# A change to a kernel

A Trainium2 kernel in Tile for eight cores. Each change is traced through the code before it is run; then its result is given, and at the end why.

## The inputs

From the reference program:

~~~python
D_MODEL = 1024
BATCH = 1
SEQ = 1024
DEPTH = 1
N_MIXERS = 4
HEAD_DIM = 64
N_Q_HEADS = D_MODEL // HEAD_DIM
N_KV_HEADS = 4
GQA_GROUP = N_Q_HEADS // N_KV_HEADS
ATTN_Q_DIM = N_Q_HEADS * HEAD_DIM
ATTN_KV_DIM = N_KV_HEADS * HEAD_DIM
ATTN_IN_DIM = ATTN_Q_DIM + 2 * ATTN_KV_DIM
SWA_WINDOW = 128
SWA_BLOCK = 128
MOBA_BLOCK = 256
MOBA_TOP_K = 3
MOBA_Q_CHUNK = 64
GLA_HEADS = 4
GLA_KEY_DIM = D_MODEL // (2 * GLA_HEADS)
GLA_VAL_DIM = D_MODEL // GLA_HEADS
GLA_GATE_RANK = 16
GLA_GATE_TEMP = 16.0
GLA_IN_DIM = 2 * GLA_HEADS * GLA_KEY_DIM + 2 * GLA_HEADS * GLA_VAL_DIM + GLA_GATE_RANK
HGRN_EXPAND = 128
HGRN_HEADS = D_MODEL // HGRN_EXPAND
HGRN_KEY_DIM = HGRN_EXPAND
HGRN_VAL_DIM = D_MODEL // HGRN_HEADS
HGRN_IN_DIM = 4 * D_MODEL
LIN_CHUNK = 64
D_FF = ((8 * D_MODEL + 3 * 256 - 1) // (3 * 256)) * 256
RMS_EPS = 1e-6
kernel_name = 'hybrid_swa_moba_gla_hgrn2_trunk'
_drawn_inputs = setup_float32
def setup_float32(seed: int = 0) -> dict:
    key = jax.random.key(0)
    ks = jax.random.split(key, 20)
    n_a, n_b, n_c, n_d = [(DEPTH - kind + N_MIXERS - 1) // N_MIXERS for kind in range(N_MIXERS)]
    def normal(k, shape):
        return jax.random.normal(k, shape, jnp.float32)
    def dense(k, shape, fan_in):
        return normal(k, shape) * (fan_in ** -0.5)
    def gain(k, shape):
        return 1.0 + 0.02 * normal(k, shape)
    return {
        'x': normal(ks[0], (BATCH, SEQ, D_MODEL)),
        'norm_mix': gain(ks[1], (DEPTH, D_MODEL)),
        'norm_ffn': gain(ks[2], (DEPTH, D_MODEL)),
        'swa_w_in': dense(ks[3], (n_a, D_MODEL, ATTN_IN_DIM), D_MODEL),
        'swa_sinks': 0.5 * normal(ks[4], (n_a, N_Q_HEADS)),
        'swa_w_out': dense(ks[5], (n_a, ATTN_Q_DIM, D_MODEL), ATTN_Q_DIM),
        'moba_w_in': dense(ks[6], (n_b, D_MODEL, ATTN_IN_DIM), D_MODEL),
        'moba_w_out': dense(ks[7], (n_b, ATTN_Q_DIM, D_MODEL), ATTN_Q_DIM),
        'gla_w_in': dense(ks[8], (n_c, D_MODEL, GLA_IN_DIM), D_MODEL),
        'gla_w_decay_up': dense(ks[9], (n_c, GLA_GATE_RANK, GLA_HEADS * GLA_KEY_DIM), GLA_GATE_RANK),
        'gla_b_decay': 0.1 * normal(ks[10], (n_c, GLA_HEADS * GLA_KEY_DIM)),
        'gla_out_norm': gain(ks[11], (n_c, GLA_VAL_DIM)),
        'gla_w_out': dense(ks[12], (n_c, GLA_HEADS * GLA_VAL_DIM, D_MODEL), GLA_HEADS * GLA_VAL_DIM),
        'hgrn_w_in': dense(ks[13], (n_d, D_MODEL, HGRN_IN_DIM), D_MODEL),
        'hgrn_lb_logits': 0.5 * normal(ks[14], (DEPTH, HGRN_HEADS * HGRN_KEY_DIM)),
        'hgrn_out_norm': gain(ks[15], (n_d, HGRN_VAL_DIM)),
        'hgrn_w_out': dense(ks[16], (n_d, HGRN_HEADS * HGRN_VAL_DIM, D_MODEL), HGRN_HEADS * HGRN_VAL_DIM),
        'ffn_w_gate_up': dense(ks[17], (DEPTH, D_MODEL, 2 * D_FF), D_MODEL),
        'ffn_w_down': dense(ks[18], (DEPTH, D_FF, D_MODEL), D_FF),
        'final_norm': gain(ks[19], (D_MODEL,)),
    }
def setup_float32(seed=0):
    import zlib
    import numpy as np
    out = dict(_drawn_inputs(seed))
    spreads = {}
    factors = {'norm_mix': 5.393, 'norm_ffn': 3.905, 'final_norm': 22.731, 'swa_sinks': 33.859}
    for name, (base, spread) in spreads.items():
        noise = np.random.default_rng([zlib.crc32(name.encode()), seed]).standard_normal(out[name].shape)
        drawn = base * np.exp(spread * noise) if base else spread * noise
        out[name] = __import__('jax').numpy.asarray(drawn.astype(out[name].dtype))
    for name, factor in factors.items():
        out[name] = (out[name] * factor).astype(out[name].dtype)
    return out
def setup_inputs():
    return {k: jnp.asarray(v).astype(jnp.bfloat16) for k, v in setup_float32(0).items()}
~~~

## The kernel

This version passes the check below.

~~~python
import functools
import concourse.bass as bass
from concourse import mybir
from concourse.kernels.custom_comms.operand import DstId, remote_transfer
from concourse.libnrt import (
    TRN2_NUM_CORES_PER_NODE,
    PhysicalAddress,
    get_dma_mask_from_physical,
    logical_to_physical_core_id,
)
from concourse.masks import make_identity
NODE = TRN2_NUM_CORES_PER_NODE
BF = mybir.dt.bfloat16
F16 = mybir.dt.float16
F32 = mybir.dt.float32
ALU = mybir.AluOpType
ACTF = mybir.ActivationFunctionType
ENG = mybir.EngineType
N_CORES = 8
TOK = 128
D = 1024
KD = D // 128
N_HEADS = 16
FH = 1408
NF = FH // 128
EPS = 1e-6
BIG = 1.0e30
SLOPES = [2.0 ** (-8.0 * (h + 1) / N_HEADS) for h in range(N_HEADS)]
GROUPS = [(0, 4), (4, 7), (7, 11)]
def input_shard_spec():
    return {
        "x": (None, ("core_a", "core_b", "hbm"), None),
        "ffn_w_down": (None, "hbm", None),
    }
@functools.cache
def _phys(node_id_4):
    return [
        logical_to_physical_core_id(lg, node_id_4, trn_type="TRN2")
        for lg in range(NODE)
    ]
def _mask(src, dst):
    return get_dma_mask_from_physical(src, dst)
def _n(mask):
    return bin(mask).count("1")
class _Arm:
    def __init__(self, arm):
        self.rank = arm.logical % N_CORES
        ph = _phys(arm.node_id_4 & 1)
        base = arm.logical - self.rank
        self.ph = [ph[base + r] for r in range(N_CORES)]
    def mask(self, src, dst):
        return _mask(self.ph[src], self.ph[dst])
    def send(self, cc, sem, dst_rank, dst, src):
        pa = PhysicalAddress.from_phys(self.ph[dst_rank])
        cc.remote_dma_fused(
            [
                remote_transfer(
                    dst_ids=[DstId(rid=pa.rid, pnc=pa.pnc)],
                    dma_engine_mask=self.mask(self.rank, dst_rank),
                    remote_sem=sem.sem,
                    src=src,
                    dst=dst,
                )
            ]
        )
def kernel(tc, ins, outs):
    nc = tc.nc
    with (
        tc.sbuf_pool(name="const", bufs=1) as cp,
        tc.sbuf_pool(name="work", bufs=3) as wp,
        tc.psum_pool(name="ps", bufs=1) as ps,
    ):
        with tc.manual_schedule():
            _kernel(tc, nc, ins, outs, cp, wp, ps)
SCHEDULE = """
P1:DVE A1:ACT q0:PE P2:DVE A2:ACT tab:ACT P3:DVE P4:DVE qe0:DVE xt0:PE q1:PE ev0a:DVE
ev0b:ACT snk:DVE K0o:PE qe1:ACT K0p:PE K1o:PE ke0:ACT ke1:ACT K1p:PE s0:PE ke2:ACT s1:PE
r0a:DVE ke3:ACT Voa:PE r0b:DVE x0a:ACT Vob:PE r1a:DVE x0b:ACT s2:PE r1b:DVE q2:PE
x1a:ACT r2a:DVE n0:DVE x1b:ACT d0:DVE r2b:DVE Vpa:PE x2a:ACT qe2:DVE s3:PE x2b:ACT
n1:DVE d1:DVE Vpb:PE r3a:DVE T0:PE r3b:DVE ve:ACT T1:PE s4:PE n2:DVE e0:DVE x3a:ACT
q3:PE d2:POOL x3b:ACT r4a:DVE e1:ACT r4b:DVE p0:PE n3:DVE x4a:ACT s5:PE qe3:DVE T2:PE
o0:DVE x4b:ACT d3:DVE s6:PE p1:PE r5a:DVE e2:ACT w0:PE r5b:DVE o1:ACT n4:DVE T3:PE
x5a:ACT d4:DVE s7:PE r6a:DVE x5b:ACT p2:PE w1:PE r6b:DVE e3:ACT n5:DVE d5:DVE T4:PE
o2:ACT r7a:DVE x6a:ACT T5:PE e4:DVE p3:PE x6b:ACT w2:PE o3:DVE x7a:ACT r7b:DVE p4:PE
e5:ACT n6:DVE w3:PE d6:DVE o4:DVE x7b:ACT T6:PE p5:PE n7:DVE e6:ACT w4:PE d7:DVE o5:DVE
T7:PE p6:PE e7:ACT tab2:ACT w5:PE o6:DVE p7:PE w6:PE o7:DVE w7:PE
"""
def _kernel(tc, nc, ins, outs, cp, wp, ps):
    sync_dep = mybir.DependencyInfo(
        mybir.DependencyClass.Sync, mybir.DependencyReason.DATA
    )
    def bank(tag, shape, dt=F32):
        bufs = 2 if tag in ("s", "pT") else 1
        return ps.tile(shape, dt, tag=tag, name=tag, bufs=bufs)
    xp_sb = cp.tile([128, D], BF, name="xp_sb")
    h2p = cp.tile([128, KD, TOK], BF, name="h2p")
    prt_o = cp.tile([128, D], BF, name="prt_o")
    prt_e = cp.tile([128, D], BF, name="prt_e")
    fin = [cp.tile([128, D + 2], BF, name=f"fin{r}") for r in range(1, N_CORES)]
    x_sb = cp.tile([128, D], BF, name="x_sb")
    nw = cp.tile([16, 128], BF, name="nw")
    sink_b = cp.tile([128, N_HEADS], BF, name="sink_b")
    wf = cp.tile([128, D], BF, name="wf")
    win = ins["swa_w_in"][0].rearrange("(k p) c -> p k c", p=128)
    wk = cp.tile([128, KD, 256], BF, name="wk")
    wv = cp.tile([128, KD, 256], BF, name="wv")
    wq = [cp.tile([128, KD, 256], BF, name=f"wq{i}", tag=f"wq{i}") for i in range(4)]
    issued = []
    def load(out, in_, window=4, eng=None):
        d = (eng or nc.sync).dma_start(out=out, in_=in_)
        if len(issued) >= window and eng is None:
            tc.add_manual_dep(
                d.ins, issued[-window].ins.name, sync_dep, reason="window"
            )
        issued.append(d)
        return d
    load(x_sb[:], ins["x"][0])
    def load_in(t, c, js=(0, 1), window=4):
        for j in js:
            k4 = slice(4 * j, 4 * j + 4)
            load(t[:, k4], win[:, k4, c : c + 256], window)
    load_in(wq[0], 0, (0,))
    nc.sync.dma_start(
        out=nw[0:8, :], in_=ins["norm_mix"][0].rearrange("(k p) -> k p", p=128)
    )
    nc.sync.dma_start(
        out=nw[8:16, :], in_=ins["norm_ffn"][0].rearrange("(k p) -> k p", p=128)
    )
    load_in(wq[0], 0, (1,))
    load_in(wq[1], 256, window=3)
    load_in(wk, 1024)
    nc.sync.dma_start(
        out=sink_b[:], in_=ins["swa_sinks"][0].partition_broadcast(128)
    )
    load_in(wv, 1280)
    load_in(wq[2], 512)
    load_in(wq[3], 768)
    pid = nc.sync.partition_id()
    half = nc.sync.snap((pid % 2) * FH)
    wov = ins["swa_w_out"][0].rearrange("(q j p) c -> p q j c", p=64, j=4)
    wo = [cp.tile([128, 4, D], BF, name=f"wo{P}") for P in range(2)]
    for P in range(2):
        for e in range(2):
            load(wo[P][64 * e : 64 * e + 64], wov[:, 2 * P + e])
    gu = ins["ffn_w_gate_up"][0].rearrange("(k p) c -> p k c", p=128)
    wg, wu = [], []
    for gi, (a, b) in enumerate(GROUPS):
        n = (b - a) * 128
        tg = [cp.tile([128, 4, n], BF, name=f"wg{gi}_{j}") for j in range(2)]
        tu = [cp.tile([128, 4, n], BF, name=f"wu{gi}_{j}") for j in range(2)]
        for tl, base in ((tg, 0), (tu, 2 * FH)):
            for j in range(2):
                src = gu[:, 4 * j : 4 * j + 4, bass.ds(half + base + a * 128, n)]
                if gi == 2 and tl is tu and j == 1:
                    late_up = (tl[j][:], src)
                else:
                    load(tl[j][:], src, window=3)
        wg.append(tg)
        wu.append(tu)
    dist = cp.tile([128, 256], F32, name="dist")
    nc.gpsimd.iota(
        dist[:],
        pattern=[[-1, 256]],
        base=128,
        channel_multiplier=1,
        allow_small_or_imprecise_dtypes=True,
    )
    junk = cp.tile([128, D], BF, name="junk")
    wrm = cp.tile([128, 512], BF, name="wrm")
    eps_c = cp.tile([128, 1], F32, name="eps_c")
    nc.vector.memset(eps_c[:], EPS)
    warm = cp.tile([128, 1], F32, name="warm")
    ones = cp.tile([128, 128], BF, name="ones")
    nc.vector.memset(ones[:], 1.0)
    def table(func):
        nc.scalar.activation(warm[:], eps_c[:], func)
    def sqrt(out, sumsq, bias=None):
        nc.scalar.activation(
            out, sumsq, ACTF.Sqrt, scale=1.0 / D, bias=eps_c[:] if bias is None else bias
        )
    def rsqrt(out, sumsq, bias=None):
        sqrt(out, sumsq, bias)
        nc.vector.reciprocal(out, out)
    kT = cp.tile([128, 4, 256], F16, name="kT", tag="t2k2")
    table(ACTF.Sqrt)
    warm_ps = bank("o", [128, 512])
    def warm_pe(n):
        for _ in range(n):
            nc.tensor.matmul(
                warm_ps[:], wrm[:, 0:128], wrm[:], start=True, stop=True
            )
    ident = cp.tile([128, 128], BF, name="ident")
    ident_h = cp.tile([128, 128], F16, name="ident_h")
    own = dist[:, 128:256]
    nc.vector.tensor_scalar(ident[:], own, 0.0, None, ALU.is_equal)
    nc.vector.tensor_scalar(ident_h[:], own, 0.0, None, ALU.is_equal)
    nc.vector.memset(wrm[:], 0.0)
    warm_pe(4)
    for lo, pattern, mult, op in (
        (128, [[-1, 128]], 1, ALU.is_ge),
        (0, [[1, 128]], -1, ALU.is_gt),
    ):
        nc.gpsimd.affine_select(
            out=dist[:, lo : lo + 128],
            in_=dist[:, lo : lo + 128],
            pattern=pattern,
            compare_op=op,
            fill=BIG,
            base=0,
            channel_multiplier=mult,
        )
    for g in range(4):
        c = 64 * (1 - g % 2)
        nc.gpsimd.memset(kT[c : c + 64, g], 0.0)
    bias = cp.tile([128, N_HEADS, 257], F32, name="bias")
    def build_bias(h):
        if h % 2:
            nc.scalar.mul(bias[:, h, 0:256], dist[:], SLOPES[h])
        else:
            nc.vector.tensor_scalar(
                bias[:, h, 0:256], dist[:], SLOPES[h], None, ALU.mult
            )
    for h in range(11):
        build_bias(h)
    nsink = cp.tile([128, N_HEADS], F32, name="nsink")
    with tc.collective(
        replica_groups=[list(range(N_CORES))],
        shared_outs=[xp_sb[:], h2p[:], prt_o[:], prt_e[:]] + [f[:] for f in fin],
        sems=8 + N_CORES - 1,
    ) as cc:
        s_h2 = cc.sems[0]
        s_x = cc.sems[1]
        s_o = cc.sems[2:4]
        s_e = cc.sems[4:8]
        s_fin = cc.sems[8:]
        def switch(engine):
            for arm in tc.SwitchCoreId([engine], n=4 * NODE):
                yield _Arm(arm)
        for a in switch(ENG.Pool):
            if a.rank < N_CORES - 1:
                a.send(cc, s_x, a.rank + 1, xp_sb[:], x_sb[:])
            if a.rank:
                cc.wait_inc(s_x, _n(a.mask(a.rank - 1, a.rank)), acquire=[xp_sb[:]])
            else:
                nc.gpsimd.memset(xp_sb[:], 0.0)
        x1_ps = [None, None]
        def residual():
            for j in range(2):
                x1_ps[j] = bank("xb" if j else "xa", [128, 4, TOK])
                for m in range(4):
                    c = (4 * j + m) * 128
                    nc.tensor.matmul(
                        x1_ps[j][:, m],
                        x_sb[:, c : c + 128],
                        ident[:],
                        start=(m == 0),
                        stop=False,
                        skip_group_check=True,
                    )
        nwT_ps = bank("q", [128, 16], BF)
        nwT = cp.tile([128, 16], F32, name="nwT")
        ss = cp.tile([128, 3], F32, name="ss")
        rstd = cp.tile([128, 2], F32, name="rstd")
        xn = [cp.tile([128, D], F16, name=f"xn{b}", tag=f"t2k{b}") for b in range(2)]
        junk2 = cp.tile([128, 512], BF, name="junk2")
        def sumsq_act(src, c):
            nc.scalar.activation(
                junk[:, 0:512], src[:, 0:512], ACTF.Square, accum_out=ss[:, c : c + 1]
            )
        def sumsq_dve(src):
            nc.vector.tensor_tensor_reduce(
                out=junk2[:],
                in0=src[:, 512:1024],
                in1=src[:, 512:1024],
                scale=1.0,
                scalar=0.0,
                op0=ALU.mult,
                op1=ALU.add,
                accum_out=ss[:, 2:3],
            )
        def sumsq_add(c):
            nc.vector.tensor_tensor(
                ss[:, c : c + 1], ss[:, c : c + 1], ss[:, 2:3], ALU.add
            )
        sumsq_act(x_sb, 1)
        sumsq_dve(x_sb)
        sumsq_add(1)
        rsqrt(rstd[:, 1:2], ss[:, 1:2])
        nc.vector.tensor_scalar(xn[1][:], x_sb[:], rstd[:, 1:2], None, ALU.mult)
        for h in range(11, N_HEADS):
            build_bias(h)
        for a in switch(ENG.Pool):
            if a.rank == 0:
                nc.gpsimd.memset(bias[:, :, 0:128], BIG)
        for t in (prt_o, prt_e):
            nc.gpsimd.memset(t[:], 0.0)
        hT = cp.tile([128, KD, 256], F16, name="hT")
        def xtrans(b):
            t_ps = [
                bank(tag, [128, n, TOK], F16)
                for tag, n in zip(("s", "s") if b else ("s", "o"), (5, 3))
            ]
            for k in range(KD):
                nc.tensor.transpose(
                    t_ps[k // 5][:, k % 5],
                    xn[b][:, k * 128 : k * 128 + 128],
                    ident_h[:],
                )
            return t_ps
        def evac(b, t_ps, j):
            bs = slice(128 * b, 128 * b + 128)
            if j == 0:
                nc.vector.tensor_tensor(
                    hT[:, 0:5, bs],
                    t_ps[0][:],
                    nwT[:, 0:5].unsqueeze(2).to_broadcast([128, 5, TOK]),
                    ALU.mult,
                )
            else:
                for k in range(5, 8):
                    nc.scalar.mul(hT[:, k, bs], t_ps[1][:, k - 5], nwT[:, k : k + 1])
        residual()
        warm_pe(1)
        nc.tensor.transpose(nwT_ps[:], nw[:], ident[0:16, 0:16])
        nc.vector.tensor_copy(nwT[:], nwT_ps[:])
        warm_pe(1)
        to = xtrans(1)
        warm_pe(1)
        evac(1, to, 0)
        evac(1, to, 1)
        v = cp.tile([128, 2, 256], F16, name="v")
        qT = cp.tile([128, 8, TOK], F16, name="qT")
        k_ps = [None, None]
        v_ps = []
        def kproj(P, b):
            if k_ps[P] is None:
                k_ps[P] = bank("pT", [128, 256])
            bs = slice(128 * b, 128 * b + 128)
            for k in range(KD):
                nc.tensor.matmul(
                    k_ps[P][:, bs],
                    wk[:, k, P * 128 : P * 128 + 128],
                    hT[:, k, bs],
                    start=(k == 0),
                    stop=(k == KD - 1),
                )
        def kevac(g, copy):
            P, e = divmod(g, 2)
            r = slice(64 * e, 64 * e + 64)
            copy(kT[r, g], k_ps[P][r, :])
        def vproj(b, ks):
            if not v_ps:
                v_ps.append(bank("o", [128, 2, 256]))
            for k in ks:
                nc.tensor.matmul(
                    v_ps[0][:, b],
                    hT[:, k, 128 * b : 128 * b + 128],
                    wv[:, k],
                    start=(k == 0),
                    stop=(k == KD - 1),
                )
        def vevac(copy):
            copy(v[:], v_ps[0][:])
        st_q = {}
        def qproj(i):
            q_ps = bank("q", [128, 2, TOK])
            for c in range(2):
                P, j = divmod(2 * i + c, 4)
                for k in range(KD):
                    for e in range(2):
                        nc.tensor.matmul(
                            q_ps[64 * e : 64 * e + 64, c],
                            wq[2 * P + e][:, k, 64 * j : 64 * j + 64],
                            hT[:, k, 128:256],
                            start=(k == 0),
                            stop=(k == KD - 1),
                        )
            st_q[i] = q_ps
        def qevac(i, eng):
            o, q_ps = qT[:, 2 * i : 2 * i + 2], st_q.pop(i)
            if eng == "ACT":
                nc.scalar.mul(o, q_ps[:], -0.125)
            else:
                nc.vector.tensor_scalar(o, q_ps[:], -0.125, None, ALU.mult)
        ngm = cp.tile([128, N_HEADS], F32, name="ngm")
        den = cp.tile([128, N_HEADS], F32, name="den")
        oT = cp.tile([128, KD, TOK], F16, name="oT")
        st_s, st_p, st_r, st_d, st_tp, st_t, st_o = {}, {}, {}, {}, {}, {}, {}
        def scores(t):
            s_ps = bank("s", [128, 2, 256])
            for e in range(2):
                nc.tensor.matmul(
                    s_ps[:, e], qT[:, t], kT[:, 2 * (t // 4) + e], start=True, stop=True
                )
            st_s[t] = s_ps
        def head(t, e):
            P, j = divmod(t, 4)
            return 8 * P + 4 * e + j
        def rowmax(t, e):
            h = head(t, e)
            nc.vector.tensor_tensor_reduce(
                out=bias[:, h, 0:256],
                in0=st_s[t][:, e],
                in1=bias[:, h, 0:256],
                scale=1.0,
                scalar=nsink[:, h : h + 1],
                op0=ALU.add,
                op1=ALU.min,
                accum_out=ngm[:, h : h + 1],
            )
        def exps(t, e):
            h, c = head(t, e), 2 * t + e
            if e == 0:
                st_p[t] = wp.tile([128, 2, 257], F16, name="p_sb", bufs=4)
            nc.scalar.activation(
                st_p[t][:, e],
                bias[:, h],
                ACTF.Exp,
                bias=ngm[:, h : h + 1],
                scale=-1.0,
                accum_out=den[:, c : c + 1],
            )
        def recip(t):
            st_r[t] = wp.tile([128, 2], F32, name="rd")
            nc.vector.reciprocal(st_r[t][:], den[:, 2 * t : 2 * t + 2])
        def diag(t, eng):
            dg = wp.tile([128, 2, 128], F16, name="dg")
            for e in range(2):
                (nc.gpsimd if eng == "POOL" else nc.vector).tensor_scalar(
                    dg[:, e], ident_h[:], st_r[t][:, e : e + 1], None, ALU.mult
                )
            st_d[t] = dg
        def transp(t):
            pT_ps = bank("pT", [128, 2, 2, TOK])
            for e in range(2):
                for b in range(2):
                    nc.tensor.matmul(
                        pT_ps[:, e, b],
                        st_p[t][:, e, 128 * b : 128 * b + 128],
                        st_d[t][:, e],
                        start=True,
                        stop=True,
                    )
            st_tp[t] = pT_ps
        def tevac(t, copy):
            pT_ps = st_tp.pop(t)
            pT = wp.tile([128, 2, 2, TOK], F16, name="pT")
            copy(pT[:], pT_ps[:])
            st_t[t] = pT
        def pv(t):
            if t % 4 == 0:
                st_o[0] = bank("o", [128, 4, TOK])
            o_ps = st_o[0][:, t % 4]
            for b in range(2):
                for e in range(2):
                    g = 2 * (t // 4) + e
                    nc.tensor.matmul(
                        o_ps[64 * e : 64 * e + 64, :],
                        v[:, b, g * 64 : g * 64 + 64],
                        st_t[t][:, e, b],
                        start=(b == 0),
                        stop=(b == 1),
                    )
        def oevac(t, copy):
            copy(oT[:, t], st_o[0][:, t % 4])
        def outp(t):
            for m in range(KD):
                nc.tensor.matmul(
                    x1_ps[m // 4][:, m % 4],
                    wo[t // 4][:, t % 4, m * 128 : m * 128 + 128],
                    oT[:, t],
                    start=False,
                    stop=(t == 7),
                    skip_group_check=True,
                )
        copies = {"ACT": nc.scalar.copy, "DVE": nc.vector.tensor_copy}
        xt = {}
        def run(task, eng):
            op, arg = task[0], task[1:]
            if task == "xt0":
                xt[0] = xtrans(0)
            elif task in ("ev0a", "ev0b"):
                evac(0, xt[0], int(task == "ev0b"))
            elif task == "P1":
                sumsq_dve(xp_sb)
            elif task == "A1":
                sumsq_act(xp_sb, 0)
            elif task == "P2":
                sumsq_add(0)
            elif task == "A2":
                sqrt(rstd[:, 0:1], ss[:, 0:1])
            elif task == "P3":
                nc.vector.reciprocal(rstd[:, 0:1], rstd[:, 0:1])
            elif task == "P4":
                nc.vector.tensor_scalar(
                    xn[0][:], xp_sb[:], rstd[:, 0:1], None, ALU.mult
                )
            elif task == "snk":
                nc.vector.tensor_scalar(
                    bias[:, :, 256], sink_b[:], -1.0, None, ALU.mult
                )
                nc.vector.tensor_scalar(nsink[:], sink_b[:], -1.0, None, ALU.mult)
            elif task == "tab":
                table(ACTF.Exp)
            elif task == "tab2":
                table(ACTF.Sqrt)
            elif op == "K":
                kproj(int(arg[0]), int(arg[1] == "o"))
            elif op == "V":
                ks = range(4) if arg[1] == "a" else range(4, 8)
                vproj(int(arg[0] == "o"), ks)
            elif task == "ve":
                vevac(copies[eng])
            elif task[:2] == "qe":
                qevac(int(task[2]), eng)
            elif task[:2] == "ke":
                kevac(int(task[2]), copies[eng])
            elif op == "r":
                rowmax(int(arg[0]), int(arg[1] == "b"))
            elif op == "x":
                exps(int(arg[0]), int(arg[1] == "b"))
            elif op == "d":
                diag(int(arg), eng)
            elif op == "e":
                tevac(int(arg), copies[eng])
            elif op == "o":
                oevac(int(arg), copies[eng])
            else:
                {"q": qproj, "s": scores, "n": recip, "T": transp, "p": pv, "w": outp}[
                    op
                ](int(arg))
        for item in SCHEDULE.split():
            run(*item.split(":"))
        h2o = cp.tile([128, KD, TOK], BF, name="h2o", tag="t2k0")
        h2 = cp.tile([128, KD, TOK], BF, name="h2", tag="t2k1")
        x1b = cp.tile([128, KD, TOK], BF, name="x1b")
        sq = cp.tile([128, KD, TOK], BF, name="sq")
        for m in (4, 6):
            nc.vector.tensor_tensor(
                h2o[:, m : m + 2],
                x1_ps[1][:, m - 4 : m - 2],
                nwT[:, 8 + m : 10 + m].unsqueeze(2).to_broadcast([128, 2, TOK]),
                ALU.mult,
            )
        for m in range(4):
            nc.scalar.mul(h2o[:, m], x1_ps[0][:, m], nwT[:, 8 + m : 9 + m])
        for j in range(2):
            nc.scalar.activation(sq[:, 4 * j : 4 * j + 4], x1_ps[j][:], ACTF.Square)
        def proj(hT, w, tag, n, k_outer=False):
            acc = bank(tag, [128, n, TOK])
            order = (
                [(f, k) for k in (0, 4, 5, 1, 6, 7, 2, 3) for f in range(n)]
                if k_outer
                else [(f, k) for f in range(n) for k in range(KD)]
            )
            for f, k in order:
                nc.tensor.matmul(
                    acc[:, f],
                    w[k // 4][:, k % 4, f * 128 : f * 128 + 128],
                    hT[:, k],
                    start=(k == 0 and (f == 0 or not k_outer)),
                    stop=(k == KD - 1),
                    skip_group_check=True,
                )
            return acc
        acts = [
            cp.tile([128, 2 * (b - a), TOK], BF, name=f"act{gi}")
            for gi, (a, b) in enumerate(GROUPS)
        ]
        def put_act(gi, partner, sg, u):
            n = GROUPS[gi][1] - GROUPS[gi][0]
            nc.vector.tensor_tensor(
                acts[gi][:, bass.ds(slot[n][partner], n)], sg[:], u, ALU.mult
            )
        rstd2 = cp.tile([128, TOK], F32, name="rstd2")
        for gi in range(2):
            n = GROUPS[gi][1] - GROUPS[gi][0]
            g_ps = proj(h2o, wg[gi], "s", n, k_outer=(gi == 0))
            if gi == 0:
                ss_ps = bank("q", [128, TOK])
                for m in range(KD):
                    nc.tensor.matmul(
                        ss_ps[:], ones[:], sq[:, m], start=(m == 0), stop=(m == KD - 1)
                    )
                rsqrt(rstd2[:], ss_ps[:])
                table(ACTF.Silu)
                for m in range(KD):
                    scaled_rows = nc.vector.scalar_tensor_tensor(
                        h2[:, m],
                        x1_ps[m // 4][:, m % 4],
                        nwT[:, 8 + m : 9 + m],
                        rstd2[:],
                        ALU.mult,
                        ALU.mult,
                    )
                for a in switch(ENG.Pool):
                    a.send(cc, s_h2, a.rank ^ 1, h2p[:], h2[:])
                    cc.wait_inc(s_h2, _n(a.mask(a.rank ^ 1, a.rank)), acquire=[h2p[:]])
                d = load(*late_up, window=3)
                tc.add_manual_dep(d.ins, scaled_rows.ins.name, sync_dep, reason="h2")
                wdv = ins["ffn_w_down"][0].rearrange("(k p) c -> p k c", p=128)
                wd = []
                for f in range(0, NF, 2):
                    nf = min(2, NF - f)
                    t = cp.tile([128, nf, D], BF, name=f"wd{f}")
                    load(t[:], wdv[:, f : f + nf, :], window=3)
                    wd.append(t)
                load(wf[:], ins["final_norm"][:].partition_broadcast(128), window=3)
                for j in range(2):
                    nc.scalar.copy(x1b[:, 4 * j : 4 * j + 4], x1_ps[j][:])
            u_ps = proj(h2o, wu[gi], "pT", n)
            sg = wp.tile([128, n, TOK], BF, name="sg")
            gs = wp.tile([128, n, TOK], F32, name="gs", bufs=2)
            ur = wp.tile([128, n, TOK], BF, name="ur")
            rb = rstd2[:].unsqueeze(1).to_broadcast([128, n, TOK])
            nc.vector.tensor_tensor(gs[:], g_ps[:], rb, ALU.mult)
            nc.scalar.activation(sg[:], gs[:], ACTF.Silu)
            nc.vector.tensor_tensor(ur[:], u_ps[:], rb, ALU.mult)
            if gi == 0:
                odd = nc.vector.snap(nc.vector.partition_id() % 2)
                slot = {
                    n: (nc.vector.snap(odd * n), nc.vector.snap(n - odd * n)) for n in (4, 3)
                }
                odd8, even8 = nc.vector.snap(odd * KD), nc.vector.snap(KD - odd * KD)
            put_act(gi, 0, sg, ur[:])
        x1n = cp.tile([128, D], BF, name="x1n", tag="t2k2")
        for j in range(2):
            n_ps = bank("xb" if j else "xa", [128, 512])
            for m in range(4):
                nc.tensor.matmul(
                    n_ps[:, m * 128 : m * 128 + 128],
                    x1b[:, 4 * j + m],
                    ident[:],
                    start=True,
                    stop=True,
                )
            nc.scalar.copy(x1n[:, 512 * j : 512 * j + 512], n_ps[:])
        h2s = cp.tile([128, 2 * KD, TOK], BF, name="h2s", tag="wq2")
        for src, first in ((h2, odd8), (h2p, even8)):
            nc.vector.tensor_copy(h2s[:, bass.ds(first, KD)], src[:])
        def scaled(gi, rows, put):
            n = GROUPS[gi][1] - GROUPS[gi][0]
            g_ps = proj(rows, wg[gi], "s", n)
            u_ps = proj(rows, wu[gi], "pT", n)
            sg = wp.tile([128, n, TOK], BF, name="sg")
            nc.scalar.activation(sg[:], g_ps[:], ACTF.Silu)
            put(sg, u_ps)
        def put_last(parity):
            def put(sg, u_ps):
                nc.vector.tensor_tensor(
                    acts[2][:, 4 * parity : 4 * parity + 4], sg[:], u_ps[:], ALU.mult
                )
            return put
        for gi in range(2):
            scaled(gi, h2p, lambda sg, u_ps: put_act(gi, 1, sg, u_ps[:]))
        scaled(2, h2s[:, KD : 2 * KD], put_last(1))
        chunks = [(0, 512), (512, 768), (768, 896), (896, 1024)]
        def down(acc, parity, c0, c1):
            for f in range(NF):
                gi = next(i for i, g in enumerate(GROUPS) if f < g[1])
                a, b = GROUPS[gi]
                nc.tensor.matmul(
                    acc[:],
                    acts[gi][:, parity * (b - a) + f - a],
                    wd[f // 2][:, f % 2, c0:c1],
                    start=(f == 0),
                    stop=(f == NF - 1),
                    skip_group_check=True,
                )
        def exchange(owner, sems, dst, src, cols):
            for a in switch(ENG.Pool):
                for sem, (c0, c1) in zip(sems, cols):
                    if a.rank % 2 != owner:
                        a.send(cc, sem, a.rank ^ 1, dst[:, c0:c1], src[:, c0:c1])
                    else:
                        cc.wait_inc(
                            sem, _n(a.mask(a.rank ^ 1, a.rank)), acquire=[dst[:, c0:c1]]
                        )
        x2 = cp.tile([128, D], F32, name="x2", tag="wq0")
        pout_t = cp.tile([128, 2, D], BF, name="pout", tag="wq1")
        pout = [pout_t[:, p] for p in range(2)]
        y_o = cp.tile([128, D], BF, name="y_o")
        ssf = cp.tile([128, 6], F32, name="ssf")
        rs = cp.tile([128, 2], F32, name="rs")
        halves = [slice(0, 512), slice(512, 1024)]
        def sumsq_rows(src, cs, c):
            nc.vector.tensor_tensor_reduce(
                out=junk[:, cs],
                in0=src,
                in1=src,
                scale=1.0,
                scalar=0.0,
                op0=ALU.mult,
                op1=ALU.add,
                accum_out=ssf[:, c : c + 1],
            )
        d_o = [bank("o" if j else "q", [128, 512]) for j in range(2)]
        for j, cs in enumerate(halves):
            down(d_o[j], 1, 512 * j, 512 * j + 512)
            nc.scalar.copy(pout[1][:, cs], d_o[j][:])
            nc.vector.tensor_tensor(x2[:, cs], d_o[j][:], x1n[:, cs], ALU.add)
        exchange(1, s_o, prt_o, pout[1], [(0, 512), (512, 1024)])
        for j, cs in enumerate(halves):
            nc.vector.tensor_tensor(x2[:, cs], x2[:, cs], prt_o[:, cs], ALU.add)
            sumsq_rows(x2[:, cs], cs, j)
        nc.vector.tensor_scalar(
            ssf[:, 0:1], ssf[:, 0:1], 1.0 / D, EPS, ALU.mult, ALU.add
        )
        scaled(2, h2s[:, 0:KD], put_last(0))
        table(ACTF.Sqrt)
        rsqrt(rs[:, 1:2], ssf[:, 1:2], bias=ssf[:, 0:1])
        for cs in halves:
            nc.vector.scalar_tensor_tensor(
                y_o[:, cs], x2[:, cs], rs[:, 1:2], wf[:, cs], ALU.mult, ALU.mult
            )
        d_e = [
            bank(tag, [128, c1 - c0]) for tag, (c0, c1) in zip(("xa", "xb", "s", "s"), chunks)
        ]
        x2e_t = cp.tile([128, D], F32, name="x2e", tag="wq3")
        x2e = x2e_t[:, 0:512]
        for i, (c0, c1) in enumerate(chunks):
            down(d_e[i], 0, c0, c1)
            nc.scalar.copy(pout[0][:, c0:c1], d_e[i][:])
            if i == 0:
                nc.vector.tensor_tensor(
                    x2e[:], d_e[0][:], x1n[:, 0:512], ALU.add
                )
        for a in switch(ENG.Pool):
            if a.rank % 2:
                fin_r = fin[a.rank - 1][:, 0:D]
                a.send(cc, s_fin[a.rank - 1], 0, fin_r, y_o[:])
                for sem, (c0, c1) in zip(s_e, chunks):
                    a.send(cc, sem, a.rank ^ 1, prt_e[:, c0:c1], pout[0][:, c0:c1])
            else:
                for sem, (c0, c1) in zip(s_e, chunks):
                    cc.wait_inc(
                        sem, _n(a.mask(a.rank ^ 1, a.rank)), acquire=[prt_e[:, c0:c1]]
                    )
                if a.rank == 0:
                    for r in (1, 3, 5, 7):
                        cc.wait_inc(
                            s_fin[r - 1], _n(a.mask(r, 0)), acquire=[fin[r - 1][:, 0:D]]
                        )
        def square(i, src):
            c0, c1 = chunks[i]
            nc.scalar.activation(
                junk[:, c0:c1], src, ACTF.Square, accum_out=ssf[:, 2 + i : 3 + i]
            )
        def fold(i):
            nc.vector.tensor_scalar(
                ssf[:, 2 + i : 3 + i],
                ssf[:, 2 + i : 3 + i],
                1.0 / D,
                ssf[:, 1 + i : 2 + i] if i else EPS,
                ALU.mult,
                ALU.add,
            )
        xw = cp.tile([128, D + 2], BF, name="xw")
        xw_rs = xw[:, D : D + 2].bitcast(F32)
        cols = [slice(*c) for c in chunks]
        lo, last = cols[0], len(chunks) - 1
        nc.vector.tensor_tensor(x2e[:], x2e[:], prt_e[:, lo], ALU.add)
        nc.vector.tensor_tensor(xw[:, lo], x2e[:], wf[:, lo], ALU.mult)
        sumsq_rows(x2e[:], lo, 2)
        fold(0)
        for i in range(1, last + 1):
            for src in (x1n, prt_e):
                nc.tensor.matmul(
                    d_e[i][:],
                    ident[:],
                    src[:, cols[i]],
                    start=False,
                    stop=True,
                    skip_group_check=True,
                )
            square(i, d_e[i][:])
            if i < last:
                fold(i)
            nc.vector.tensor_tensor(xw[:, cols[i]], d_e[i][:], wf[:, cols[i]], ALU.mult)
        rsqrt(xw_rs, ssf[:, 2 + last : 3 + last], bias=ssf[:, 1 + last : 2 + last])
        late = (2, 4, 6)
        for a in switch(ENG.Pool):
            if a.rank in late:
                r, sem = a.rank, s_fin[a.rank - 1]
                for c in (lo, cols[1], slice(768, D + 2)):
                    a.send(cc, sem, 0, fin[r - 1][:, c].bitcast(F32), xw[:, c].bitcast(F32))
            elif a.rank == 0:
                for r in late:
                    cc.wait_inc(
                        s_fin[r - 1], 3 * _n(a.mask(r, 0)), acquire=[fin[r - 1][:]]
                    )
        for a in switch(ENG.DVE):
            if a.rank == 0:
                for r in (0,) + late:
                    t = fin[r - 1] if r else xw
                    nc.vector.tensor_scalar(
                        t[:, 0:D], t[:, 0:D], t[:, D : D + 2].bitcast(F32), None, ALU.mult
                    )
        ov = outs[0][0].rearrange("(r p) f -> r p f", p=TOK)
        for a in switch(ENG.SP):
            if a.rank == 0:
                for r in (1, 3, 5, 7, 0) + late:
                    nc.sync.dma_start(out=ov[r], in_=(fin[r - 1] if r else xw)[:, 0:D])
~~~

## The check

Each version is built for the chip and then run in the instruction-level simulator with its race detector on. The run must end, and the outputs must be finite and agree with the reference within bounds. A version can fail by a data race, a semaphore race, a deadlock, NaN or inf, wrong values, a read of memory that it has not written, or a refusal by the build. The simulator fills memory that was never written with NaN and refuses most reads of bytes that still belong to an earlier tile. Tile gives a tile its slot at its first write; tiles of one tag take their slots in the order in which the code first writes them, while other ready work may be reordered; a deadlock over slots is found when the kernel is built.

## Change 1, to the kernel above

~~~diff
--- before.py
+++ after.py
@@ -209,9 +209,6 @@
             base=0,
             channel_multiplier=mult,
         )
-    for g in range(4):
-        c = 64 * (1 - g % 2)
-        nc.gpsimd.memset(kT[c : c + 64, g], 0.0)
     bias = cp.tile([128, N_HEADS, 257], F32, name="bias")
     def build_bias(h):
         if h % 2:
@@ -390,7 +387,11 @@
             s_ps = bank("s", [128, 2, 256])
             for e in range(2):
                 nc.tensor.matmul(
-                    s_ps[:, e], qT[:, t], kT[:, 2 * (t // 4) + e], start=True, stop=True
+                    s_ps[:, e],
+                    qT[64 * e : 64 * e + 64, t],
+                    kT[64 * e : 64 * e + 64, 2 * (t // 4) + e],
+                    start=True,
+                    stop=True,
                 )
             st_s[t] = s_ps
         def head(t, e):
~~~

### Trace

1. Hunks in order.
   - Hunk 1 deletes four Pool memsets of `kT[c : c + 64, g]`, c = 64, 0, 64, 0. It touches tile `kT` (tag `t2k2`, [128, 4, 256] F16).
   - Hunk 2 narrows both matmul operands in `scores` from 128 partitions to `64 * e : 64 * e + 64`. The output stays `s_ps[:, e]` in the PSUM tile of tag `s`, [128, 2, 256] F32.

2. Do the deleted memsets leave bytes that something still reads? `kevac` writes `kT[r, g]` with r = 64e to 64e+64 and e = g % 2. So g=0 fills partitions 0-63, g=1 fills 64-127, g=2 fills 0-63, g=3 fills 64-127. The memsets filled the opposite halves. The new read is `kT[64 * e : 64 * e + 64, 2 * (t // 4) + e]`:
   - t=0: (0-63, g=0) and (64-127, g=1).
   - t=3: the same pair.
   - t=4 and t=7: (0-63, g=2) and (64-127, g=3).
   Each read is exactly a half that `copy(kT[r, g], k_ps[P][r, :])` writes over all 256 columns. No unwritten half is read.

3. Are those evacuations traced before the reads? SCHEDULE has `ke0:ACT ke1:ACT K1p:PE s0:PE ke2:ACT s1:PE r0a:DVE ke3:ACT`, and `s4` comes much later. `s0` to `s3` need g=0,1 and `s4` to `s7` need g=2,3, so every write precedes its reader and Tile draws the dependency. No explicit wait belonged to the memsets.

4. Does the slot of `kT` move? Its first write is now `ke0` instead of the memset. The other tile of `t2k2` is `x1n`, first written after all the tasks, by `nc.scalar.copy(x1n[...])`. The order within the tag is unchanged, so nothing is reversed.

5. Are the values still right? `qproj` puts `wq[2 * P + e]` into `q_ps[64 * e : 64 * e + 64, c]`, and `qevac` copies that into `qT`. Rows 64e to 64e+63 of `qT[:, t]` are thus the queries of kv group 2P+e. Previously the other 64 rows met zeros of `kT`; now they are left out. The sum is the same. Operand starts of 0 and 64 agree between lhsT and rhs, are legal row-tile starts, and K = 64 on both sides.

6. Where do the two outputs land? `s_ps` has 2 × 256 × 4 = 2048 bytes per partition, which is one whole bank. e=0 writes bytes 0-1023 and e=1 bytes 1024-2047, both on partitions 0-127, so all four quadrants are shared. With `start=True` on each, the second clears the bank's written-bits, but neither group accumulates further, so that alone harms nothing.

7. What orders the two writes? Before, both matmuls used all 128 rows. Now e=0 occupies row groups 0-1 and e=1 row groups 2-3. The Trainium skill's page "TensorE: Matmul & The Clock Gate" says loads for a non-conflicting row group are pulled ahead and matmuls on distinct row groups run concurrently, starting about 4 ns apart. So queue order does not separate the two write streams here. The loop `for e in range(2)` holds nothing between them, and both sit on one TensorE queue, where Tile adds queue order only.

8. Is concurrent writing allowed in one bank? The page "PSUM — Partial Sum Buffer" says different row tiles may not access the same bank at the same time, that software must ensure it, and that two such writes to one bank × quadrant were measured to raise the collision error at 4 or more columns. These have 256 columns each. Disjoint columns do not help, because the conflict is by bank and quadrant. This happens at t=0 and repeats identically at t=3 and t=7.

9. Do neighbouring cases of the passing code hide the same pattern? `pv` and `qproj` split the output partitions `64 * e : 64 * e + 64`, making column tiles over disjoint quadrants, and they keep K = 128. That is the permitted form and differs from the new one. Successive `scores` calls alternate between the two buffers of tag `s`, so the e=1 write of one t and the e=0 write of the next hit different banks. The conflict lies inside each call.

10. Weighing: coverage, layout, slots and operand legality hold. The single fault is two row tiles writing one bank with no ordering, first met at `s0` and repeated in all eight calls. The likely first report is a PSUM bank conflict from the race detector. The remaining doubt is whether the check models row-tile concurrency; if it does not, the values would agree.

Verdict before the run: it fails with a data race (chance of passing: 12 in 100).

### Result

The version failed with a data race.

~~~text
concourse.bass_interp.WorkerRaceCondition: Worker process crashed during simulation: 1 (exit code 1), 2 (exit code 1), 3 (exit code 1), 4 (exit code 1), 5 (exit code 1), 6 (exit code 1), 7 (exit code 1), 8 (exit code 1)
Worker 1 raised bass_rust.PsumBankConflict: PSUM bank conflict (core 0): PE WRITE(s_1424) and the earlier PE WRITE(s_1424) both use PSUM bank 5, partitions 0-31, and nothing orders them: the earlier instruction is PE instruction #258 and engine PE is only synchronized with PE instructions through #224. PSUM collision: two Tensor Engine matmuls from different row tiles (stationary operands at SBUF partitions 0 and 64, tiling mode 64x128) write the same PSUM bank quadrant (partitions 0-127 and 0-127) without ordering. The PE array runs different row tiles of one tiling mode concurrently; on trn2 [cut]
Prior Instruction I-1425 :  PE Matmult wait:S[Activation_88]>=22 out=[dt.float32@s_1424_set:[[512, 128], [1, 256]]] in=[dt.float16@kT_182_set:[[1024, 64], [1, 256]], dt.float16@qT_1293_set:[[1024, 64], [1, 128]]] start_tensor_calc=True stop_tensor_calc=True tile_size=(64, 128) tile_position=(0, 0) ldweights=False  update:S[PE_88]++1 layer=timed_kernel
Current Instruction I-1426 :  PE Matmult wait:S[Activation_88]>=23 out=[dt.float32@s_1424_set+256:[[512, 128], [1, 256]]] in=[dt.float16@kT_182_set+65792:[[1024, 64], [1, 256]], dt.float16@qT_1293_set+65536:[[1024, 64], [1, 128]]] start_tensor_calc=True stop_tensor_calc=True tile_size=(64, 128) tile_position=(64, 0) ldweights=False  update:S[PE_88]++1 layer=timed_kernel
Prior Instruction Traceback:
File "kernel.py", line 74, in kernel
_kernel(tc, nc, ins, outs, cp, wp, ps)
File "kernel.py", line 534, in _kernel
run(*item.split(":"))
File "kernel.py", line 530, in run
{"q": qproj, "s": scores, "n": recip, "T": tran
~~~

## Trying a fix

Step 8 found it: I-1425 and I-1426 are `scores`' e=0 and e=1 matmuls, tile positions (0, 0) and (64, 0), bank 5. All eight banks are taken, so the repair regroups the two `s` buffers: one per e, two t each.

~~~diff
--- before.py
+++ after.py
@@ -76,9 +76,9 @@
 P1:DVE A1:ACT q0:PE P2:DVE A2:ACT tab:ACT P3:DVE P4:DVE qe0:DVE xt0:PE q1:PE ev0a:DVE
 ev0b:ACT snk:DVE K0o:PE qe1:ACT K0p:PE K1o:PE ke0:ACT ke1:ACT K1p:PE s0:PE ke2:ACT s1:PE
-r0a:DVE ke3:ACT Voa:PE r0b:DVE x0a:ACT Vob:PE r1a:DVE x0b:ACT s2:PE r1b:DVE q2:PE
+r0a:DVE ke3:ACT Voa:PE r0b:DVE x0a:ACT Vob:PE r1a:DVE x0b:ACT r1b:DVE s2:PE q2:PE
 x1a:ACT r2a:DVE n0:DVE x1b:ACT d0:DVE r2b:DVE Vpa:PE x2a:ACT qe2:DVE s3:PE x2b:ACT
 n1:DVE d1:DVE Vpb:PE r3a:DVE T0:PE r3b:DVE ve:ACT T1:PE s4:PE n2:DVE e0:DVE x3a:ACT
 q3:PE d2:POOL x3b:ACT r4a:DVE e1:ACT r4b:DVE p0:PE n3:DVE x4a:ACT s5:PE qe3:DVE T2:PE
-o0:DVE x4b:ACT d3:DVE s6:PE p1:PE r5a:DVE e2:ACT w0:PE r5b:DVE o1:ACT n4:DVE T3:PE
+o0:DVE x4b:ACT d3:DVE p1:PE r5a:DVE e2:ACT w0:PE r5b:DVE s6:PE o1:ACT n4:DVE T3:PE
 x5a:ACT d4:DVE s7:PE r6a:DVE x5b:ACT p2:PE w1:PE r6b:DVE e3:ACT n5:DVE d5:DVE T4:PE
 o2:ACT r7a:DVE x6a:ACT T5:PE e4:DVE p3:PE x6b:ACT w2:PE o3:DVE x7a:ACT r7b:DVE p4:PE
@@ -385,8 +385,10 @@
         st_s, st_p, st_r, st_d, st_tp, st_t, st_o = {}, {}, {}, {}, {}, {}, {}
         def scores(t):
-            s_ps = bank("s", [128, 2, 256])
+            if t % 2 == 0:
+                st_s[t // 2] = [bank("s", [128, 2, 256]) for _ in range(2)]
+            s_ps = st_s[t // 2]
             for e in range(2):
                 nc.tensor.matmul(
-                    s_ps[:, e],
+                    s_ps[e][:, t % 2],
                     qT[64 * e : 64 * e + 64, t],
                     kT[64 * e : 64 * e + 64, 2 * (t // 4) + e],
@@ -394,5 +396,4 @@
                     stop=True,
                 )
-            st_s[t] = s_ps
         def head(t, e):
             P, j = divmod(t, 4)
@@ -402,5 +403,5 @@
             nc.vector.tensor_tensor_reduce(
                 out=bias[:, h, 0:256],
-                in0=st_s[t][:, e],
+                in0=st_s[t // 2][e][:, t % 2],
                 in1=bias[:, h, 0:256],
                 scale=1.0,
~~~

Each `s` tile now receives only one row tile, and the two live tiles hold different banks. A later pair reuses a bank only after `rowmax` has read it. The new risk is a slot deadlock: `s2`, `s4` and `s6` wait for every `rowmax` of the previous pair; as a precaution `s2` moves behind `r1b` and `s6` behind `r5b`; `s4` already follows `r3b`. The bank count stays at eight, and no ordering cycle appears, so passing is likely. Chance of passing: 88 in 100.

The patched version passed the check.

The pass confirms that one bank per `e` closes the fault, with the contraction still 64 rows and the memsets still gone; the patched version was not run on a chip. It cures the fault. It gives up an overlap: `s2`, `s4` and `s6` now wait for both `rowmax` reads of the call just before (`r1`, `r3`, `r5`), where each used to wait only for those of the call two before. `s3` and `s5` likewise wait for `r2` and `r4`, whose reads are in the banks that they write. No run tested either SCHEDULE move alone, so the need for them is not proven.

## Why change 1 failed

The deciding rule stands in the message and in the Trainium skill's "PSUM — Partial Sum Buffer": different row tiles of one tiling mode run concurrently and may not write one bank quadrant unordered. Before the change both matmuls of a call used all 128 rows, so there was a single row tile and queue order was enough. On a chip the fault would do harm too: the page measured error 1004 at 4 or more columns, and here there are 256.

The trace in hindsight. The forecast was right. Step 7 decided it, by seeing that K = 64 at starts 0 and 64 makes row tiles which queue order does not separate; step 8 supplied the bank rule. Both hold. The failing run settles the doubt left in step 10: the check does model row-tile concurrency. It also confirms `s0` as the first place; it stopped there, so it did not reach the repeats that step 8 names. The values of steps 2 to 5 were not compared in that run, but the patched version keeps the deleted memsets and the narrowed operands and passed, which bears those steps out.

To carry over. When a change narrows matmul operands to partition slices, check whether neighbouring matmuls have become different row tiles of one tiling mode that write the same PSUM bank and quadrants; disjoint columns and TensorE queue order do not make that safe.
